# A change to a kernel

A Trainium2 kernel in raw Bass. Each change is traced through the code before it is run; then its result is given, and at the end why.

## The inputs

From the reference program:

~~~python
D_MODEL = 2048
BATCH = 1
SEQ = 256
DEPTH = 1
DEC_BATCH = 8
DEC_SEQ = 4
PAST_LEN = 256
PAGE_SIZE = 128
HEAD_DIM = 128
N_HEADS_TOTAL = D_MODEL // HEAD_DIM
N_HEADS_B = N_HEADS_TOTAL // 2
N_GROUPS_A = N_HEADS_TOTAL - N_HEADS_B
W_B = N_HEADS_B * HEAD_DIM
W_A = N_GROUPS_A * HEAD_DIM
D_MIX = W_A + W_B
CHUNK = 128
MOBA_BLOCK = 256
MOBA_TOPK = 3
MOBA_GATHER_ROWS = 64
NUM_BUCKETS = 32
MAX_DISTANCE = 1024
CONV_W = 3
D_FF = ((8 * D_MODEL // 3 + 127) // 128) * 128
ALPHA = (2 * DEPTH) ** 0.25
BETA = (8 * DEPTH) ** -0.25
LN_EPS = 1e-5
NEG_INF = -1e30
kernel_name = 'hymba_gmlp_moba_convffn_decoder_step'
_drawn_inputs = setup_inputs
def setup_inputs(seed: int = 0) -> dict:
    key = jax.random.key(seed)
    ks = jax.random.split(key, 32)
    f32 = jnp.float32
    n_pages = PAST_LEN // PAGE_SIZE
    n_used = DEC_BATCH * n_pages
    n_phys = n_used + max(1, n_used // 4)
    def nrm(k, shape, s):
        return jax.random.normal(k, shape, f32) * s
    page_table = jax.random.permutation(ks[0], n_phys)[:n_used].reshape(DEC_BATCH, n_pages).astype(jnp.int32)
    return {
        'x_prompt': nrm(ks[1], (BATCH, SEQ, D_MODEL), 1.0),
        'x_sample': nrm(ks[2], (DEC_BATCH, DEC_SEQ, D_MODEL), 1.0),
        'cache_k': nrm(ks[3], (DEPTH, n_phys, PAGE_SIZE, N_HEADS_B, HEAD_DIM), 1.0),
        'cache_v': nrm(ks[4], (DEPTH, n_phys, PAGE_SIZE, N_HEADS_B, HEAD_DIM), 1.0),
        'state_ffn_conv': nrm(ks[5], (DEPTH, DEC_BATCH, CONV_W - 1, 2 * D_FF), 1.0),
        'page_table': page_table,
        'c_prompt': nrm(ks[6], (BATCH, D_MODEL), 1.0),
        'c_sample': nrm(ks[7], (DEC_BATCH, D_MODEL), 1.0),
        'w_ada': nrm(ks[8], (DEPTH, D_MODEL, 6 * D_MODEL), 0.5 * D_MODEL ** -0.5),
        'b_ada': nrm(ks[9], (DEPTH, 6 * D_MODEL), 0.02),
        'w_in': nrm(ks[10], (DEPTH, D_MODEL, 3 * W_B + 2 * W_A), D_MODEL ** -0.5),
        'ln_sgu_g': 1.0 + nrm(ks[11], (DEPTH, W_A), 0.1),
        'ln_sgu_b': nrm(ks[12], (DEPTH, W_A), 0.02),
        'w_s': nrm(ks[13], (DEPTH, N_GROUPS_A, CHUNK, CHUNK), CHUNK ** -0.5),
        'b_s': 1.0 + nrm(ks[14], (DEPTH, N_GROUPS_A, CHUNK), 0.1),
        'rel_bias': nrm(ks[15], (NUM_BUCKETS, N_HEADS_B), 0.5),
        'norm_a_g': 1.0 + nrm(ks[16], (DEPTH, W_A), 0.1),
        'norm_b_g': 1.0 + nrm(ks[17], (DEPTH, W_B), 0.1),
        'w_out': nrm(ks[18], (DEPTH, D_MIX, D_MODEL), BETA * D_MIX ** -0.5),
        'ln1_g': 1.0 + nrm(ks[19], (DEPTH, D_MODEL), 0.1),
        'ln1_b': nrm(ks[20], (DEPTH, D_MODEL), 0.02),
        'w_up': nrm(ks[21], (DEPTH, D_MODEL, 2 * D_FF), D_MODEL ** -0.5),
        'w_conv': nrm(ks[22], (DEPTH, CONV_W, 2 * D_FF), CONV_W ** -0.5),
        'b_conv': nrm(ks[23], (DEPTH, 2 * D_FF), 0.02),
        'w_down': nrm(ks[24], (DEPTH, D_FF, D_MODEL), BETA * D_FF ** -0.5),
        'ln2_g': 1.0 + nrm(ks[25], (DEPTH, D_MODEL), 0.1),
        'ln2_b': nrm(ks[26], (DEPTH, D_MODEL), 0.02),
    }
def setup_inputs(seed=0):
    import zlib
    import numpy as np
    out = dict(_drawn_inputs(seed))
    spreads = {}
    factors = {'ln_sgu_b': 2.905,
     'b_s': 6.115,
     'norm_a_g': 5.522,
     'norm_b_g': 5.584,
     'ln1_b': 2.878,
     'b_conv': 8.0,
     'ln2_b': 2.907}
    for name, (base, spread) in spreads.items():
        noise = np.random.default_rng([zlib.crc32(name.encode()), seed]).standard_normal(out[name].shape)
        drawn = base * np.exp(spread * noise) if base else spread * noise
        out[name] = __import__('jax').numpy.asarray(drawn.astype(out[name].dtype))
    for name, factor in factors.items():
        out[name] = (out[name] * factor).astype(out[name].dtype)
    return out
~~~

## The kernel

This version passes the check below. Parts that the changes do not touch are left out, as marked.

~~~python
import math
from contextlib import ExitStack
import concourse.bass as bass
import numpy as np
from concourse import mybir
F32 = mybir.dt.float32
F32R = mybir.dt.float32r
I32 = mybir.dt.int32
ALU = mybir.AluOpType
ACT = mybir.ActivationFunctionType
AX = mybir.AxisListType
P = 128
D = 2048
# ... lines 14 to 21 left out
KT = D // P
# ... lines 23 to 34 left out
RING = 4
# ... lines 36 to 44 left out
TD_IN, TD_OUT = 0, 3 * 40
TD_UP = [3 * 48, 3 * 60, 3 * 72]
# ... lines 47 to 54 stand in the diff
C_ID, C_TRI, C_M32, C_MP, C_MN, C_BD = 0, 128, 256, 512, 544, 576
C_ALL = 608
# ... lines 57 to 80 left out
class Steps:
    def __init__(self, eng, sem):
        self.eng, self.sem, self.n, self.it, self.per, self.start = eng, sem, 0, None, 0, 0
    def link(self, ins):
        self.n += 1
        ins.then_inc(self.sem, 1)
        self.eng.wait_ge(self.sem, self.n if self.it is None else self.it * self.per + self.n)
    def enter(self, it, per):
        self.it, self.per, self.start = it, per, self.n
    def leave(self, iterations):
        assert self.n - self.start == self.per, (self.n - self.start, self.per)
        self.n += self.per * (iterations - 1)
        self.it = None
def decoder_layer_program(nc, io, n_phys):
    with ExitStack() as ctx:
        base = (nc.sbuf_base + 31) // 32 * 32
        ctx.enter_context(nc.sbuf_tensor("arena", [P, SBUF_BYTES // 4], F32))
        top = 0
        def place(name, shape, dt=F32, over=None):
            nonlocal top
            size = (4 * int(np.prod(shape[1:])) + 31) // 32 * 32
            offset = top if over is None else over
            if over is None:
# ... lines 104 to 106 left out
        T = KT * ROWS
        xT, _ = place("xT", [P, T])
        hH, o_h = place("hH", [P, T], F32R)
        hL, _ = place("hL", [P, T], F32R)
        modT, _ = place("modT", [P, 96 * MODS])
        vec, _ = place("vec", [P, V_ALL])
        cst, _ = place("cst", [P, C_ALL])
        ones, _ = place("ones", [P, P])
        cT, _ = place("cT", [P, KT * 32])
        raw, _ = place("raw", [P, RING * SLAB])
        wH, _ = place("wH", [P, RING * SLAB], F32R)
        wL, _ = place("wL", [P, RING * SLAB], F32R)
        ada, _ = place("ada", [P, RING * 1024])
        adaS, _ = place("adaS", [P, 512])
        past, _ = place("past", [P, 2 * FT * 16])
        wsT, o_ws = place("wsT", [P, HEADS * P])
        bd, o_bd = place("bd", [SAMP, HEADS * SAMP])
        small, _ = place("small", [P, 160])
        cw, _ = place("cw", [P, 16])
        pages, _ = place("pages", [1, 16], I32)
        S4, o_s4 = place("S4", [P, 4 * ROWS])
        RN, _ = place("RN", [P, 2 * ROWS], over=o_s4)
# ... lines 129 to 134 left out
        mix, _ = place("mix", [P, 32 * ROWS], F32R, over=o_proj)
        H32, _ = place("H32", [P, 4 * ROWS], over=o_v)
        hot, _ = place("hot", [BUCKETS + 1, REL_N], over=o_vn)
        rbias, _ = place("rbias", [BUCKETS + 1, HEADS], over=o_vn + 1568)
        bvec, _ = place("bvec", [HEADS, 2 * REL_N], over=o_vn + 1632)
        RR, _ = place("RR", [P, 2 * ROWS], over=o_vas)
        VA, _ = place("VA", [P, 2 * 1024], over=o_va)
        Tm, _ = place("Tm", [P, 2 * 512], over=o_s4)
        Lp, _ = place("Lp", [P, 2 * 384], over=o_va)
        Pp, _ = place("Pp", [P, 2 * 384], over=o_va + 3072)
        PTp, _ = place("PTp", [P, 2 * 384], over=o_va + 6144)
        TB, _ = place("TB", [P, HEADS * 256], over=o_h)
        BS, _ = place("BS", [P, 1024], over=o_h + 8192)
        Ls, _ = place("Ls", [P, 2 * ROWS], over=o_h + 8192)
        SBi, _ = place("SBi", [P, 2 * ROWS], over=o_h + 12288)
        E4, _ = place("E4", [P, 2 * TOK], over=o_h + 14592)
        Qm, _ = place("Qm", [P, 2 * 256], over=o_h + 14624)
        PTs, _ = place("PTs", [P, 4 * P], over=o_h + 16672)
        PN, _ = place("PN", [SAMP, 2 * P], over=o_h + 18720)
        KV, _ = place("KV", [P, 2 * 2048], over=o_h + 20480)
        SG, _ = place("SG", [P, 1024], over=o_h + 28672)
        SH, _ = place("SH", [P, 1024], over=o_h + 32768)
        PTm, _ = place("PTm", [P, 2 * 512], over=o_ws)
        OS, _ = place("OS", [P, 2 * P], over=o_bd)
        top = region
        ffH, _ = place("ffH", [P, 16 * ROWS], F32R)
        ffL, _ = place("ffL", [P, 16 * ROWS], F32R)
        U, _ = place("U", [P, 4 * UW])
        CV, o_cv = place("CV", [P, 4 * CW])
        SA, o_sa = place("SA", [P, 2 * CW])
        Ff, _ = place("Ff", [P, 2 * ROWS])
        E, _ = place("E", [P, 2 * FT * 18])
        DG, _ = place("DG", [P, 6 * P], over=o_cv)
        H2, _ = place("H2", [P, 4 * ROWS], over=o_sa)
        ps = ctx.enter_context(nc.psum_tensor("ps", [P, 8, 512], F32))
        bias_rows = nc.dram_tensor("bias_rows", [2 * HEADS, REL_N], F32, kind="Internal").ap()
        ident = cst[:, C_ID:C_ID + P]
        def sem(name):
            return ctx.enter_context(nc.semaphore(name))
# ... lines 174 to 179 left out
        ada_used = sem("ada_used")
        bank_full = [sem(f"bank_full{i}") for i in range(8)]
# ... lines 182 to 186 left out
        adaS_ready = sem("adaS_ready")
# ... lines 188 to 208 left out
        JOBS = {}
        def take(pe, job, bank, it=0, per=0):
            if taken[bank]:
                pe.wait_ge(bank_free[bank], taken[bank] + it * per)
            JOBS[job] = (bank, done[bank], taken[bank], per)
            taken[bank] += 1
            return ps[:, bank, :]
        def fill(ins, job):
            done[JOBS[job][0]] += 1
            ins.then_inc(bank_full[JOBS[job][0]], 1)
        def filled(eng, job, it=0):
            bank, n, _, per = JOBS[job]
            eng.wait_ge(bank_full[bank], n + 1 + it * per)
            return ps[:, bank, :]
        def release(ins, job):
            ins.then_inc(bank_free[JOBS[job][0]], 1)
        def released(eng, job, it=0):
            bank, _, n, per = JOBS[job]
            eng.wait_ge(bank_free[bank], n + 1 + it * per)
# ... lines 228 to 254 left out
        def _(pe):
            def products(s, i, rhs_hi, rhs_lo, banks, first, last, ktiles=2, taking=None):
                pe.wait_ge(split_done, s + 1)
                n = len(banks)
                for kk in range(ktiles):
                    for t in range(n):
                        w = (i % RING) * SLAB + (kk * n + t) * P
                        start, stop = first and kk == 0, last and kk == ktiles - 1
                        if start:
                            taking(t)
                        out = ps[:, banks[t], 0:ROWS]
# ... lines 266 to 272 left out
            def ada_slab(a, slot, turn, k, copies, bank=6):
                if k == 0 and not (isinstance(copies, int) and copies == 0):
                    pe.wait_ge(adaS_ready, copies)
                pe.wait_ge(ada_in[slot], turn * 16 + 16)
                for c in range(4):
                    o = slot * 1024 + 256 * c
# ... lines 279 to 287 stand in the diff
            pe.wait_ge(small_in, 16 * 2)
            pe.wait_ge(bias_in, 32)
            b = take(pe, "bias", 5)
            fill(nc.tensor.matmul(b[0:HEADS, 0:REL_N], rbias[:, :], hot[:, :], start=True, stop=True), "bias")
            pe.wait_ge(c_silu, 1)
            for k in range(ADA_STEPS):
                ada_slab(k, k % RING, k // RING, k, 0)
            ada_turn(0, ("turn", 0))
            def w_in_quarter(kg, it, loop):
                pe.wait_ge(h_ready, kg + 1)
                for i in range(IN_STEPS):
                    g, half = divmod(i, 2)
                    banks = [(4 * g + t) % 5 for t in range(4)]
                    def rhs(src):
                        def at(kk):
                            if loop:
                                return src[:, bass.ds((kg * 4 + 2 * half + kk) * ROWS, ROWS)]
                            return tile(src, kg * 4 + 2 * half + kk)
                        return at
# ... lines 307 to 317 stand in the diff
                taken[bank] += 2 * 8
# ... lines 319 to 329 stand in the diff
                    job, n = ("v", r, hg), P if r < 2 else SAMP
                    b = take(pe, job, 3 * hg + r)
                    for h in range(4):
                        mm = nc.tensor.transpose(b[0:n, h * P:(h + 1) * P], tile(proj, 16 + 4 * hg + h, r * P, r * P + n), ident)
                    fill(mm, job)
            pe.wait_ge(gelu_ready, 1)
            for r in range(3):
                for hg in range(2):
                    job, n = ("va", r, hg), P if r < 2 else SAMP
                    b = take(pe, job, 3 * hg + r)
# ... lines 340 to 346 stand in the diff
                    job = ("gate", c, gg)
                    b = take(pe, job, 2 * c + gg)
                    for g in range(4 * gg, 4 * gg + 4):
# ... lines 350 to 364 stand in the diff
                mm = nc.tensor.matmul(b[32 * hq:32 * hq + 32, hh * SAMP:(hh + 1) * SAMP], tile(proj, h, SEQ, ROWS),
                                      tile(proj, 8 + h, SEQ, ROWS), start=True, stop=True)
            fill(mm, "S new")
            take(pe, "S past 0", 6)
            take(pe, "S past 1", 7)
            def scores(h):
                b = take(pe, ("S", h), h % 2)
                q, k = lambda lo, hi: tile(proj, h, lo, hi), lambda lo, hi: tile(proj, 8 + h, lo, hi)
                nc.tensor.matmul(b[:, 0:P], q(0, P), k(0, P), start=True, stop=True)
                fill(nc.tensor.matmul(b[:, P:3 * P], q(P, 2 * P), k(0, 2 * P), start=True, stop=True), ("S", h))
            def past_scores(n):
                pe.wait_ge(kv_in[n % 2], 32 * (n // 2 + 1))
                pe.wait_ge(qm_ready, n + 1)
                for h in range(HEADS):
                    hh, hq = divmod(h, 4)
                    keys = KV[:, (n % 2) * 2048:(n % 2 + 1) * 2048].rearrange("p (g h c) -> p g h c", g=PAGES, h=HEADS)[:, :, h, :]
                    mm = nc.tensor.matmul(ps[32 * hq:32 * hq + 32, 6 + hh, 0:PAST], Qm[:, (n % 2) * 256 + h * 32:(n % 2) * 256 + (h + 1) * 32],
                                          keys, start=(n == 0), stop=(n == NSEQ - 1))
                mm.then_inc(kv_used, 1)
            def sum_squares(a, bank):
                pe.wait_ge(sq_ready, a + 1)
                job, k0 = ("sum a", 16) if a == 0 else ("sum b", 8)
                b = take(pe, job, bank)
                for k in range(8):
                    mm = nc.tensor.matmul(b[:, 0:ROWS], ones[:, :], tile(proj, k0 + k), start=(k == 0), stop=(k == 7))
                fill(mm, job)
            scores(0)
            for h in range(HEADS):
# ... lines 393 to 407 stand in the diff
                fill(nc.tensor.matmul(b[:, P:2 * P], Vrm[:, 1024 + h * P:1024 + (h + 1) * P], PTp[:, o + 2 * P:o + 3 * P],
                                      start=False, stop=True), ("PV", h))
            def out_slabs(first, last):
                for n in range(first, last):
                    g, j = divmod(n, 4)
                    if g == 0:
# ... lines 414 to 420 stand in the diff
                for kt in range(2):
                    mm = nc.tensor.transpose(b[:, (2 * hh + kt) * P:(2 * hh + kt + 1) * P], Ls[:, hh * ROWS + kt * P:hh * ROWS + (kt + 1) * P], ident)
            fill(mm, "s PT")
            b = take(pe, "s PN", 5)
# ... lines 425 to 427 left out
            take(pe, "O 0", 0)
            take(pe, "O 1", 1)
            for n in range(NSEQ):
                pe.wait_ge(kv_in[n % 2], 32 * (4 + n // 2 + 1))
                pe.wait_ge(ptm_ready, n + 1)
                for kt in range(2):
                    for h in range(HEADS):
                        hh, hq = divmod(h, 4)
                        o = (n % 2) * 512 + ((2 * hh + kt) * 4 + hq) * 32
                        mm = nc.tensor.matmul(ps[32 * hq:32 * hq + 32, hh, 0:P], PTm[:, o:o + 32],
# ... lines 438 to 440 left out
                if n:
                    out_slabs(1 + n, 2 + n)
            released(pe, "s PN")
            for h in range(HEADS):
                hh, hq = divmod(h, 4)
                mm = nc.tensor.matmul(ps[32 * hq:32 * hq + 32, hh, 0:P], PN[0:SAMP, hh * P + 32 * hq:hh * P + 32 * hq + 32],
# ... lines 447 to 450 left out
            out_slabs(9, 11)
            released(pe, "O 0")
            released(pe, "O 1")
            b = take(pe, "OT", 4)
            nc.tensor.transpose(b[:, 0:P], OS[:, 0:P], ident)
            fill(nc.tensor.transpose(b[:, P:2 * P], OS[:, P:2 * P], ident), "OT")
            out_slabs(11, 13)
            sum_squares(1, 5)
            out_slabs(13, 16)
            def turn_rows(g, ln):
                pe.wait_ge(s4_ready, 4 * ln + g + 1)
                for r, bank in enumerate((4, 5, 7)):
                    n = P if r < 2 else SAMP
                    b = take(pe, ("rows", ln, g, r), bank)
# ... lines 465 to 467 left out
            def spread_rows(ln):
                pe.wait_ge(diag_ready, ln + 1)
                for j in range(2):
                    b = take(pe, ("ln", ln, j), 4 + j)
# ... lines 472 to 476 left out
            for g in range(4):
                for j in range(4):
                    if g == 0:
                        pe.wait_ge(m_split, 8 + 2 * j + 2)
                    products(S_OUT + 16 + 4 * g + j, j, lambda kk: mix_hi(8 + 2 * j + kk), lambda kk: mix_lo(8 + 2 * j + kk),
                             range(4), j == 0, j == 3, taking=lambda t: take(pe, ("out", g, t), t))
# ... lines 483 to 486 left out
            def up_group(s, i0, job, it, per, halves=2, units=None):
                banks = [0, 1, 2, 3] if halves == 2 else [0, 2]
                for j in range(8):
                    pe.wait_ge(h2_ready, j // 2 + 1)
                    products(s + j, i0 + j, lambda kk: tile(hH, 2 * j + kk), lambda kk: tile(hL, 2 * j + kk),
# ... lines 492 to 498 stand in the diff
            for ph in range(3):
                if ph == 0:
# ... lines 501 to 507 stand in the diff
                    with pe.Fori(0, 4) as g:
                        up_group(g * 8 + S_UP[0] + 32, 0, ("up", 0, "c"), g, 1)
                    after_loop(range(4), 1, 4)
                else:
                    with pe.Fori(0, UP_GROUPS[ph]) as g:
                        up_group(g * 8 + S_UP[ph], 0, ("up", ph), g, 1)
                    after_loop(range(4), 1, UP_GROUPS[ph])
                if ph == 2:
                    up_group(S_UP[2] + 40, 0, ("up tail",), 0, 0, halves=1)
                if ph < 2:
                    with pe.Fori(0, 4) as g:
                        for j in range(8):
                            pe.wait_ge(ff_ready, GROUPS_BEFORE[ph] + j + 1)
                            products(g * 8 + S_DN[ph] + j, j, lambda kk: tile(ffH, 2 * j + kk), lambda kk: tile(ffL, 2 * j + kk),
                                     range(4), j == 0, j == 7, taking=lambda t: take(pe, ("down", ph, t), t, g, 1))
                    after_loop(range(4), 1, 4)
                else:
                    for g in range(4):
                        for j in range(6):
                            if g == 0:
                                pe.wait_ge(ff_ready, GROUPS_BEFORE[2] + j + 1)
                            products(S_DN[2] + 6 * g + j, 6 * g + j, lambda kk: tile(ffH, 2 * j + kk),
                                     lambda kk: tile(ffL, 2 * j + kk), range(4), j == 0, j == 5, ktiles=2 if j < 5 else 1,
                                     taking=lambda t: take(pe, ("down", 2, g, t), t))
# ... lines 532 to 536 left out
        def _(sp):
# ... lines 538 to 542 left out
            def load_ada(a, slot):
                if not isinstance(a, int) or a >= RING:
                    sp.wait_ge(ada_used, a - RING + 1)
                src = io["w_ada"][bass.ds(a, 1), :, :].rearrange("a p c -> (a p) c") if not isinstance(a, int) else io["w_ada"][a, :, :]
                sp.dma_start(ada[:, slot * 1024:(slot + 1) * 1024], src).then_inc(ada_in[slot], 16)
            for k in range(ADA_STEPS):
                if k >= 13:
                    load(k - 13, io["w_in"], k - 13, k - 13)
                load_ada(k, k % RING)
            load(AHEAD, io["w_in"], AHEAD, AHEAD)
            with sp.Fori(0, 3) as kg:
                for i in range(1, IN_STEPS + 1):
                    if i <= ADA_STEPS:
                        for a in (2 * i - 2, 2 * i - 1):
                            load_ada(kg * 32 + (A_IN + a), a % RING)
                    s = kg * IN_STEPS + (i + AHEAD)
# ... lines 559 to 573 stand in the diff
                load(S_UP[0] + j, io["w_up"], j, j)
            with sp.Fori(0, 2) as u:
                for i in range(16):
                    load(u * 16 + (S_UP[0] + i + AHEAD), io["w_up"], u * 16 + (i + AHEAD), (i + AHEAD) % RING)
                    load_ada(u * 16 + (A_UP + i), i % RING)
# ... lines 579 to 599 left out
        def _(act):
            def eps_col(i):
                return small[:, 140 + i:141 + i]
            def hi(s, n4, slot, cols=SLAB):
# ... lines 604 to 606 left out
                o = slot * SLAB
                nc.scalar.activation(wH[:, o:o + cols], raw[:, o:o + cols], ACT.Copy).then_inc(hi_done, 1)
# ... lines 609 to 619 stand in the diff
            act.dma_start(cT[:, :], io["cT"][:, :]).then_inc(c_in, 16)
            act.dma_start(xT[:, 0:4 * ROWS], io["xT"][:, 0:4 * ROWS]).then_inc(x_in, 16)
# ... lines 622 to 626 left out
            ada_copy(0, A_IN)
            h_hi(0)
            hi_ahead(0, 0, 0)
            with act.Fori(0, 3) as kg:
                for i in range(1, IN_STEPS + 1):
                    hi_ahead(kg * IN_STEPS, kg * 5, i)
                    if i == ADA_STEPS + 1:
                        h_hi(kg + 1)
                    if i == ADA_STEPS:
                        ada_copy(kg + 1, kg * 32 + (A_IN + 32), parts=2)
# ... lines 637 to 643 stand in the diff
                nc.scalar.activation(v, v, ACT.Gelu_apprx_tanh).then_inc(gelu_ready, 1)
            for hg in range(2):
                for r in range(2):
                    b = filled(act, ("v", r, hg))
                    release(nc.scalar.activation(Vrm[:, r * 1024 + hg * 512:r * 1024 + (hg + 1) * 512], b, ACT.Copy), ("v", r, hg))
# ... lines 649 to 655 left out
                b = filled(act, job)
                release(nc.scalar.activation(RR[:, a * ROWS:(a + 1) * ROWS], b[:, 0:ROWS], ACT.Sqrt, scale=1.0 / 1024, bias=eps_col(0)), job)
# ... lines 658 to 664 stand in the diff
                    act.wait_ge(logit_ready, h + 1)
                    o = (h % 2) * 384
# ... lines 667 to 670 left out
                if h:
# ... lines 672 to 674 left out
                    release(nc.scalar.activation(PTp[:, o:o + 384], b[:, 0:384], ACT.Copy), ("PT", g))
                    b = filled(act, ("PV", g))
                    release(nc.scalar.activation(tile(proj, g, 0, SEQ), b[:, 0:SEQ], ACT.Copy), ("PV", g))
                if h == 1:
                    root(0)
                if 4 <= h < 8:
                    mix_hi_at(2 * h - 8)
# ... lines 682 to 687 stand in the diff
                                         bias=small[:, 58 + hh:59 + hh], accum_out=small[:, 60 + hh:61 + hh])
            e.then_inc(s_exp, 1)
# ... lines 690 to 692 left out
            release(nc.scalar.activation(PTs[:, :], b, ACT.Copy), "s PT")
# ... lines 694 to 696 left out
            release(nc.scalar.activation(tiles(proj, 0, 8, SEQ, ROWS), b[:, 0:256].rearrange("p (h c) -> p h c", h=8), ACT.Copy), "OT")
# ... lines 698 to 709 left out
            def copy_sum(g, ln):
                act.wait_ge(s4_ready, 4 * ln + g + 1)
                nc.scalar.activation(tiles(xT, 4 * g, 4), tiles(S4, 0, 4), ACT.Copy).then_inc(s4_copied, 1)
# ... lines 713 to 717 left out
            def normalise(ln, scale_at, bias_at):
# ... lines 719 to 722 left out
                release(nc.scalar.activation(RN[:, 0:ROWS], b[:, 0:ROWS], ACT.Copy), ("ln", ln, 0))
# ... lines 724 to 734 left out
            for b4 in range(4):
# ... lines 736 to 738 left out
                for t in range(4):
                    s, c = (SC2 + 4 * b4 + t) * MODS, (SH2 + 4 * b4 + t) * MODS
# ... lines 741 to 745 left out
                nc.scalar.activation(tiles(hH, 4 * b4, 4), tiles(H2, 0, 4), ACT.Copy).then_inc(h2H, 1)
                affine(b4)
            def up_rows(G, job, it, s_last, td, halves=2):
# ... lines 749 to 752 left out
                for n, t in enumerate(banks):
# ... lines 754 to 758 left out
                    nc.scalar.activation(U[:, o + 2:o + 2 + SEQ], ps[:, t, 0:SEQ], ACT.Copy)
                    release(nc.scalar.activation(spread(U[:, o + SEQ + 4:o + SEQ + 5], [TOK + 2, NSEQ], [1, TOK]),
                                                 ps[:, t, SEQ:ROWS].rearrange("p (n t) -> p n t", t=TOK), ACT.Copy), (job, t))
            def up_silu(G, gg, halves=2):
# ... lines 763 to 766 left out
                nc.scalar.activation(tiles(ffH, gg * 2, halves), tiles(Ff, 0, halves), ACT.Copy).then_inc(ffH_ready, 1)
            for ph in range(3):
                s0, td, G0 = S_UP[ph], TD_UP[ph], GROUPS_BEFORE[ph]
                if ph == 0:
                    with act.Fori(0, 2) as u:
# ... lines 772 to 778 stand in the diff
                            if i % 8 == 0:
                                up_silu(u * 2 + half, u * 2 + half)
                    s1, count, G1st, job, td = s0 + 32, 4, 4, ("up", 0, "c"), td + 12
                else:
                    s1, count, G1st, job = s0, UP_GROUPS[ph], G0, ("up", ph)
# ... lines 784 to 790 left out
                if ph == 2:
                    for i in range(1, 9):
                        s = S_UP[2] + 40 + i + AHEAD
                        if i == 8:
                            up_rows(G0 + 5, ("up tail",), 0, S_UP[2] + 47, td + 15, halves=1)
# ... lines 796 to 818 left out
        def _(dve):
# ... lines 820 to 825 left out
            def mod_finish(job, bases, it=0, gate=False):
                def entries(t, base_tile, n, at=0):
                    if isinstance(base_tile, int):
                        return t[:, at + base_tile * n:at + (base_tile + 4) * n]
                    return t[:, bass.ds(base_tile * n + at, 4 * n)]
                b = filled(dve, job, it)
                for q, base_tile in enumerate(bases):
                    src = spread(b[:, 64 * (q % 2) + 256 * (q // 2):64 * (q % 2) + 256 * (q // 2) + 1], [32, 2], [P, 2], [1, MODS])
                    ins = vec_tt(spread(entries(modT, base_tile, MODS), [2 * MODS, 2], [MODS, 2], [1, MODS]), src,
                                 spread(entries(vec, base_tile, 1, V_ADA), [2, 2], [1, 2], [0, MODS]), ALU.add)
                release(ins, job)
                released(dve, job, it)
                if gate:
                    for base_tile in bases:
                        v = entries(modT, base_tile, MODS)
                        ins = vec_ts(v, v, 1.0 / ALPHA, None, ALU.mult)
                    steps.link(ins)
# ... lines 843 to 849 left out
            def h_lo(kg):
                dve.wait_ge(hH_ready, kg + 1)
                vec_tt(tiles(hL, kg * 4, 4), tiles(H32, 0, 4), tiles(hH, kg * 4, 4).bitcast(F32), ALU.subtract).then_inc(h_ready, 1)
            for bank in range(5):
                dve.sem_inc(bank_free[bank], 1)
# ... lines 855 to 861 left out
            for scale_at in (V_ADA + 16, V_ADA + SC2):
# ... lines 863 to 869 left out
            mod_finish(("turn", 0), (0, 16))
# ... lines 871 to 875 left out
            def w_in_quarter(kg, it, loop):
                for i in range(1, IN_STEPS + 1):
                    if i % 2 == 0:
                        lo(kg * IN_STEPS + (i + AHEAD), (i + AHEAD) % RING)
                    if i == ADA_STEPS + 2 and loop:
                        h_lo(kg + 1)
                    if i % 2:
                        g = i // 2
                        for t in range(4):
                            if t < 3:
                                dve.wait_ge(tile_done, kg * 30 + (TD_IN + 3 * g + t + 1))
                            else:
                                dve.wait_ge(used, kg * IN_STEPS + (i + 1))
                            k = 4 * g + t
                            release(vec_tt(tile(proj, k), ps[:, k % 5, 0:ROWS], tile(proj, k), ALU.add), ("in", loop, k))
                        lo(kg * IN_STEPS + (i + AHEAD), (i + AHEAD) % RING)
                    if i == ADA_STEPS:
                        if loop:
# ... lines 894 to 900 stand in the diff
                w_in_quarter(kg, kg, True)
                steps.leave(3)
# ... lines 903 to 910 left out
            for hg in range(2):
                b = filled(dve, ("v", 2, hg))
                release(nc.vector.tensor_copy(Vn[:, hg * 512:(hg + 1) * 512], b[0:SAMP, :]), ("v", 2, hg))
            for r in range(3):
                n = P if r < 2 else SAMP
                for hg in range(2):
                    b = filled(dve, ("va", r, hg))
                    ins = nc.vector.bn_stats(small[0:n, 12 * r + 6 * hg:12 * r + 6 * hg + 6], b[0:n, :])
# ... lines 919 to 923 left out
            for r in range(3):
                n = P if r < 2 else SAMP
                dst = VA[:, r * 1024:(r + 1) * 1024] if r < 2 else VAs[:, :]
                for hg in range(2):
                    b = filled(dve, ("va", r, hg))
                    ins = vec_ts(dst[:, hg * 512:(hg + 1) * 512], b[0:n, :], small[0:n, 36 + 2 * r:37 + 2 * r],
                                 small[0:n, 42 + r:43 + r], ALU.subtract, ALU.mult)
                    release(ins, ("va", r, hg))
# ... lines 932 to 935 left out
            for c in range(2):
                for gg in range(2):
                    b = filled(dve, ("gate", c, gg))
                    release(vec_tt(Tm[:, gg * 512:(gg + 1) * 512], b, BS[:, gg * 512:(gg + 1) * 512], ALU.add), ("gate", c, gg))
                for gg in range(2):
                    released(dve, ("gate", c, gg))
                    u = tiles(proj, 24 + 4 * gg, 4, c * P, (c + 1) * P)
                    ins = vec_tt(u, u, Tm[:, gg * 512:(gg + 1) * 512].rearrange("p (g t) -> p g t", g=4), ALU.mult)
                steps.link(ins)
            b = filled(dve, "gate decode")
            release(vec_tt(spread(Tm[:, 0:1], [SAMP, HEADS], [TOK, NSEQ], [1, TOK]), spread(b[:, 0:1], [SAMP, HEADS], [TOK, NSEQ], [1, TOK]),
                           spread(BS[:, 0:1], [P, HEADS], [0, NSEQ], [1, TOK]), ALU.add), "gate decode")
            released(dve, "gate decode")
# ... lines 949 to 961 left out
            own_queries(1)
            steps.link(vec_tt(sbn, sbn, spread(cst[:, C_MN:C_MN + 1], [0, 2], [TOK, NSEQ], [1, TOK]), ALU.add))
# ... lines 964 to 970 stand in the diff
                return spread(vec[:, at:at + KT], [1, KT], [0, MODS])
            def fold_norm():
                steps.link(vec_tt(all_mods(0), all_mods(SC2), columns(V_B1), ALU.mult))
                vec_tt(all_mods(SH2), all_mods(SH2), all_mods(0), ALU.add)
                steps.link(vec_tt(all_mods(SC2), all_mods(SC2), columns(V_G1), ALU.mult))
# ... lines 976 to 1016 left out
            for hh in range(2):
                release(vec_stt(Ls[:, hh * ROWS:hh * ROWS + PAST], ps[:, 6 + hh, 0:PAST], SCALE, SBi[:, hh * ROWS:hh * ROWS + PAST],
# ... lines 1019 to 1024 stand in the diff
                ins = vec_ts(Ls[:, hh * ROWS:(hh + 1) * ROWS], Ls[:, hh * ROWS:(hh + 1) * ROWS], small[:, 60 + hh:61 + hh], None, ALU.mult)
# ... lines 1026 to 1033 left out
            def accumulate_out(g):
                for t, bank in enumerate(OUT_BANKS):
                    tile_filled(t, TD_OUT + 3 * g, S_OUT + 4 * g + 3)
                    n, x = G1 + 4 * g + t, tile(xT, 4 * g + t, 0, SEQ)
                    vec_tt(by_seq(tiles(S4, t, 1, SEQ, ROWS), 1), by_seq(ps[:, bank:bank + 1, SEQ:ROWS], 1), mods(n, 1)[1], ALU.mult)
                    release(vec_stt(x, ps[:, bank, 0:SEQ], modT[:, n * MODS:n * MODS + 1], x, ALU.mult, ALU.add), ("out a", g, t))
# ... lines 1040 to 1080 left out
            def residual(g, ln, job, gate_tile, td, s_last):
                if ln or g:
                    dve.wait_ge(s4_copied, 4 * ln + g)
                for t in range(4):
                    tile_filled(t, td, s_last)
                    n = gate_tile + 4 * g + t
                    vec_tt(by_seq(tiles(S4, t, 1, SEQ, ROWS), 1), by_seq(ps[:, t:t + 1, SEQ:ROWS], 1), mods(n, 1)[1], ALU.mult)
# ... lines 1088 to 1241 left out
        def _(pool):
# ... lines 1243 to 1290 left out
            def group(G, job, it, halves=2):
                pool.wait_ge(conv_ready, G * 2 + 2)
                for pair, first in ((0, G * 2), (1, G * 2 + FT)):
                    copy(spread(U[:, 2 * pair * UW + SEQ + 2:2 * pair * UW + SEQ + 3], [UW, halves], [TOK + 2, NSEQ], [1, 2]),
                         spread(flat(past, first, 16, halves), [16, halves], [2, NSEQ], [1, 2]))
                    ins = copy(cw[:, 8 * pair:8 * pair + 4 * halves], flat(taps, first, 4, halves))
                ins.then_inc(past_ready, 1)
                for pair, first in ((0, G * 2), (1, G * 2 + FT)):
                    for t in range(2 * pair, 2 * pair + halves):
                        released(pool, (job, t), it)
                    e = flat(E, first, 18, halves)
# ... lines 1302 to 1307 left out
            with pool.Fori(0, 2) as u:
                group(u * 2, ("up", 0, "a"), u)
                group(u * 2 + 1, ("up", 0, "b"), u)
            with pool.Fori(0, 4) as g:
                group(g + 4, ("up", 0, "c"), g)
            for ph in (1, 2):
                with pool.Fori(0, UP_GROUPS[ph]) as g:
                    group(g + GROUPS_BEFORE[ph], ("up", ph), g)
            group(GROUPS_BEFORE[2] + 5, ("up tail",), 0, 1)
# ... lines 1317 to 1328 left out
def kernel(**inputs):
# ... lines 1330 to 1337 left out
    w_in = a["w_in"][0].reshape(KT, P, D_IN, P)
    w_in_s = f(np.stack([w_in[4 * kg + 2 * half:4 * kg + 2 * half + 2, :, 4 * g:4 * g + 4].transpose(1, 0, 2, 3).reshape(P, -1)
                         for kg in range(4) for g in range(IN_GROUPS) for half in range(2)]))
# ... lines 1341 to 1347 left out
    up_tiles = [[16 * ph + 2 * gg, 16 * ph + 2 * gg + 1, FT + 16 * ph + 2 * gg, FT + 16 * ph + 2 * gg + 1]
                for ph in range(3) for gg in range(UP_GROUPS[ph])]
# ... lines 1350 to 1355 left out
    w_ada = a["w_ada"][0]
    units = [[slice(512 * u, 512 * u + 512), slice(D + 512 * u, D + 512 * u + 512)] for u in range(4)] + \
# ... lines 1358 to 1364 stand in the diff
    col = lambda v: v.reshape(-1, P).T
    taps = np.concatenate([a["w_conv"][0], a["b_conv"]], 0).reshape(4, 2 * FT, P).transpose(2, 1, 0).reshape(P, -1)
# ... lines 1367 to 1374 left out
    arrays = {
        "xT": rows_t(a["x_prompt"], a["x_sample"]),
        "cT": f(c.T.reshape(KT, P, 32).transpose(1, 0, 2).reshape(P, -1)),
# ... lines 1378 to 1388 left out
    outs = {"yT": [P, KT * ROWS], "kvT": [P, 16 * ROWS], "va": [SAMP, 1024], "tails": [P, 2 * FT * 18]}
# ... lines 1390 to 1397 left out
    y_p, y_s = rows_of(np.asarray(r["yT"]), KT)
# ... lines 1399 to 1407 left out
~~~

## The check

Each version is built for the chip and then run in the instruction-level simulator with its race detector on. The run must end, and the outputs must be finite and agree with the reference within bounds. A version can fail by a data race, a semaphore race, a deadlock, NaN or inf, wrong values, a read of memory that it has not written, or a refusal by the build. The simulator fills memory that was never written with NaN and refuses most reads of bytes that still belong to an earlier tile. The race detector takes semaphore waits and drains, with what follows from them, as order. Queue order serves between TensorE's matmuls and transposes, except in the row-tile case below; on another engine it does not order a compute instruction's write after an earlier compute instruction's read, whatever the distance. It also counts as data races, when nothing orders them, two engines on one PSUM bank and 32-partition quadrant, reads included; two matmuls from different row tiles of one tiling mode into one bank and quadrant; and two Pool instructions in which different Q7 cores both read or both write the same 16 partitions, the cores being counted from each operand's start partition. A wait on an engine's compute instruction covers its earlier compute instructions. Most reads of SBUF or PSUM bytes last written under another tensor's name are refused, padding included.

## Change 1, to the kernel above

~~~diff
--- before.py
+++ after.py
@@ -47,8 +47,9 @@
 TD_DN = [3 * 56, 3 * 68, 3 * 77 + 1]
 GROUPS_BEFORE = [0, 8, 16]
 ADA_STEPS = 16
-ADA_PAIRS = [(1, 6), (2, 7), (3, 8), (4, 5)]
-A_IN, A_MID, A_UP = 16, 144, 160
+ADA_PAIRS = [(1, 6), (2, 7), (3, 8)]
+ADA_SINGLES = [9, 4, 5, 10, 11]
+A_IN, A_LAST, A_GATE, A_UP = 16, 112, 128, 160
 G1, SH2, SC2, G2 = 32, 48, 64, 80
 V_ADA, V_G1, V_B1, V_NA, V_NB, V_G2, V_B2, V_CONV = 0, 96, 112, 128, 136, 144, 160, 176
 V_ALL = V_CONV + 4 * 2 * FT
@@ -279,9 +280,9 @@
                     mm = nc.tensor.matmul(ps[32 * c:32 * c + 32, bank, 0:256], cT[:, 32 * k:32 * k + 32],
                                           ada[:, o:o + 256], start=(k == 0), stop=(k == ADA_STEPS - 1))
                 mm.then_inc(ada_used, 1)
-            def ada_turn(copies, job, it=0, per=0, parts=1):
+            def ada_turn(copies, job, it=0, per=0, parts=1, bank=7):
                 pe.wait_ge(adaS_ready, copies + 1)
-                b = take(pe, job, 7, it, per)
+                b = take(pe, job, bank, it, per)
                 for j in range(2 * parts):
                     mm = nc.tensor.transpose(b[:, j * P:(j + 1) * P], adaS[:, j * P:(j + 1) * P], ident)
                 fill(mm, job)
@@ -307,11 +308,14 @@
                     products(kg * IN_STEPS + i, i, rhs(hH), rhs(hL), banks, half == 0, half == 1,
                              taking=lambda t: take(pe, ("in", loop, 4 * g + t), banks[t], it, 8))
                     if i < ADA_STEPS:
-                        for part in range(2):
-                            a = 2 * i + part
-                            ada_slab(kg * 32 + (A_IN + a), a % RING, kg * 8 + (A_IN + a) // RING, i, kg + 1, 5 + part)
+                        if loop:
+                            for part in range(2):
+                                a = 2 * i + part
+                                ada_slab(kg * 32 + (A_IN + a), a % RING, kg * 8 + (A_IN + a) // RING, i, kg + 1, 5 + part)
+                        else:
+                            ada_slab(A_LAST + i, i % RING, (A_LAST + i) // RING, i, 4)
                     if i == ADA_STEPS:
-                        ada_turn(kg + 1, ("turn in", loop), it, 1, parts=2)
+                        ada_turn(kg + 1, ("turn in", loop), it, 1, parts=2 if loop else 1)
             with pe.Fori(0, 3) as kg:
                 w_in_quarter(kg, kg, True)
             for bank in range(5):
@@ -319,11 +323,10 @@
             taken[7] += 2
             done[7] += 2
             w_in_quarter(3, 0, False)
-            slabs = iter(range(ADA_STEPS))
-            def ada_slabs(n):
-                for _ in range(n):
-                    k = next(slabs)
-                    ada_slab(A_MID + k, k % RING, (A_MID + k) // RING, k, 5)
+            def ada_slabs(unit, first, last):
+                for k in range(first, last):
+                    a = A_GATE + ADA_STEPS * (unit - 4) + k
+                    ada_slab(a, k % RING, a // RING, k, unit + 1, 6 if unit == 4 else 5)
             pe.wait_ge(proj_ready, 1)
             for hg in range(2):
                 for r in range(3):
@@ -340,7 +343,7 @@
                     for h in range(4):
                         mm = nc.tensor.transpose(b[0:n, h * P:(h + 1) * P], tile(proj, 32 + 4 * hg + h, r * P, r * P + n), ident)
                     fill(mm, job)
-                    ada_slabs(1)
+                    ada_slabs(4, 2 * r + hg, 2 * r + hg + 1)
             for c in range(2):
                 pe.wait_ge(va_ready, c + 1)
                 for gg in range(2):
@@ -350,15 +353,15 @@
                         mm = nc.tensor.matmul(b[:, (g % 4) * P:(g % 4 + 1) * P], VA[:, c * 1024 + g * P:c * 1024 + (g + 1) * P],
                                               wsT[:, g * P:(g + 1) * P], start=True, stop=True)
                     fill(mm, job)
-                    ada_slabs(2)
+                    ada_slabs(4, 6 + 4 * c + 2 * gg, 8 + 4 * c + 2 * gg)
             pe.wait_ge(va_ready, 3)
             b = take(pe, "gate decode", 4)
             for g in range(HEADS):
                 mm = nc.tensor.matmul(b[:, g * SAMP:(g + 1) * SAMP], VAs[0:SAMP, g * P:(g + 1) * P],
                                       bd[0:SAMP, g * SAMP:(g + 1) * SAMP], start=True, stop=True)
             fill(mm, "gate decode")
-            ada_slabs(2)
-            ada_turn(5, ("turn", 9))
+            ada_slabs(4, 14, 16)
+            ada_turn(5, ("turn", 4))
             b = take(pe, "S new", 3)
             for h in range(HEADS):
                 hh, hq = divmod(h, 4)
@@ -393,15 +396,16 @@
                 if h + 1 < HEADS:
                     scores(h + 1)
                 if h == 1:
-                    sum_squares(0, 5)
+                    sum_squares(0, 4)
                 past_scores(h)
+                ada_slabs(5, 2 * h, 2 * h + 2)
                 pe.wait_ge(prob_ready, h + 1)
                 b = take(pe, ("PT", h), 2 + h % 2)
                 for j in range(3):
                     o = (h % 2) * 384 + j * P
                     mm = nc.tensor.transpose(b[:, j * P:(j + 1) * P], Pp[:, o:o + P], ident)
                 fill(mm, ("PT", h))
-                b = take(pe, ("PV", h), 4 + h % 2)
+                b = take(pe, ("PV", h), 4)
                 released(pe, ("PT", h))
                 o = (h % 2) * 384
                 nc.tensor.matmul(b[:, 0:2 * P], Vrm[:, h * P:(h + 1) * P], PTp[:, o:o + 2 * P], start=True, stop=False)
@@ -414,7 +418,9 @@
                         pe.wait_ge(m_split, 2 * j + 2)
                     products(S_OUT + n, n, lambda kk: mix_hi(2 * j + kk), lambda kk: mix_lo(2 * j + kk), OUT_BANKS, j == 0, j == 3,
                              taking=lambda t: take(pe, ("out a", g, t), OUT_BANKS[t]))
-            out_slabs(0, 2)
+            out_slabs(0, 1)
+            ada_turn(6, ("turn", 5), bank=4)
+            out_slabs(1, 2)
             pe.wait_ge(s_prob, 1)
             b = take(pe, "s PT", 4)
             for hh in range(2):
@@ -492,7 +498,7 @@
                              banks, j == 0, j == 7, taking=lambda t: take(pe, (job, banks[t]), banks[t], it, per))
                     if units is not None:
                         k = i0 + j
-                        ada_slab(units * 16 + (A_UP + k), k % RING, units * 4 + (A_UP + k) // RING, k, units + 6)
+                        ada_slab(units * 16 + (A_UP + k), k % RING, units * 4 + (A_UP + k) // RING, k, units + 7)
             def after_loop(banks, per, iterations):
                 for bank in banks:
                     taken[bank] += per * (iterations - 1)
@@ -501,7 +507,7 @@
                     with pe.Fori(0, 2) as u:
                         up_group(u * 16 + S_UP[0], 0, ("up", 0, "a"), u, 2, units=u)
                         up_group(u * 16 + S_UP[0] + 8, 8, ("up", 0, "b"), u, 2, units=u)
-                        ada_turn(u + 6, ("turn up",), u, 1)
+                        ada_turn(u + 7, ("turn up",), u, 1)
                     after_loop(range(4), 2, 2)
                     after_loop([7], 1, 2)
                     done[7] += 1
@@ -559,15 +565,14 @@
                     load(s, io["w_in"], s, (i + AHEAD) % RING)
             for i in range(1, IN_STEPS + 1):
                 if i <= ADA_STEPS:
-                    for a in (2 * i - 2, 2 * i - 1):
-                        load_ada(A_IN + 96 + a, a % RING)
+                    load_ada(A_LAST + i - 1, (i - 1) % RING)
                 s = 3 * IN_STEPS + i + AHEAD
                 if s < S_OUT:
                     load(s, io["w_in"], s, s % RING)
                 else:
                     load(s, io["w_out"], s - S_OUT, s % RING)
-            for k in range(ADA_STEPS):
-                load_ada(A_MID + k, k % RING)
+            for k in range(2 * ADA_STEPS):
+                load_ada(A_GATE + k, k % RING)
             for s in range(S_OUT + 4, S_UP[0]):
                 load(s, io["w_out"], s - S_OUT, s % RING)
             for j in range(3):
@@ -609,11 +614,11 @@
             def hi_ahead(s0, n0, i, end=None, cols=SLAB):
                 j = i + AHEAD
                 hi(s0 + j, n0 + j // RING, j % RING, cols)
-            def ada_copy(copies, upto, parts=1, rows_turned=0):
+            def ada_copy(copies, upto, parts=1, bank=6, turned=None):
                 act.wait_ge(ada_used, upto)
                 if not isinstance(copies, int) or copies > 0:
-                    act.wait_ge(bank_full[7], copies + rows_turned)
-                nc.scalar.activation(adaS[:, 0:256 * parts].rearrange("p (a c) -> p a c", a=parts), ps[:, 7 - parts:7, 0:256], ACT.Copy).then_inc(adaS_ready, 1)
+                    act.wait_ge(bank_full[7], copies if turned is None else turned)
+                nc.scalar.activation(adaS[:, 0:256 * parts].rearrange("p (a c) -> p a c", a=parts), ps[:, bank + 1 - parts:bank + 1, 0:256], ACT.Copy).then_inc(adaS_ready, 1)
             def h_hi(kg):
                 act.wait_ge(h32_ready, kg + 1)
                 nc.scalar.activation(tiles(hH, kg * 4, 4), tiles(H32, 0, 4), ACT.Copy).then_inc(hH_ready, 1)
@@ -637,7 +642,7 @@
             for i in range(1, IN_STEPS + 1):
                 hi_ahead(3 * IN_STEPS, 15, i)
                 if i == ADA_STEPS:
-                    ada_copy(4, A_MID, parts=2)
+                    ada_copy(4, A_GATE)
             act.wait_ge(proj_ready, 1)
             for k in (32, 24):
                 v = proj[:, k * ROWS:(k + 8) * ROWS]
@@ -658,7 +663,7 @@
             def mix_hi_at(k):
                 act.wait_ge(m_ready, k // 4 + 1)
                 nc.scalar.activation(mix_hi(k), mixed(k), ACT.Copy, scale=vec[:, V_NA + k:V_NA + k + 1]).then_inc(mH_ready, 1)
-            ada_copy(5, A_UP)
+            ada_copy(5, A_GATE + 16)
             act.wait_ge(va_stored, 16)
             for h in range(HEADS + 1):
                 if h < HEADS:
@@ -682,6 +687,7 @@
                     mix_hi_at(2 * h - 7)
             def out_step(n):
                 hi_ahead(S_OUT, S_OUT // 4, n)
+            ada_copy(6, A_UP, bank=5)
             act.wait_ge(s_logit, 1)
             for hh in range(2):
                 e = nc.scalar.activation(Ls[:, hh * ROWS:(hh + 1) * ROWS], Ls[:, hh * ROWS:(hh + 1) * ROWS], ACT.Exp,
@@ -772,7 +778,7 @@
                         for i in range(1, 17):
                             half = i // 8 - 1
                             if i == 16:
-                                ada_copy(u + 6, u * 16 + (A_UP + 16), rows_turned=4)
+                                ada_copy(u + 7, u * 16 + (A_UP + 16), turned=u + JOBS[("turn up",)][1])
                             if i % 8 == 0:
                                 up_rows(u * 2 + half, ("up", 0, "ab"[half]), u, u * 16 + (s0 + i - 1), u * 6 + (td + 3 * half))
                             hi_ahead(u * 16 + s0, u * 4 + s0 // 4, i)
@@ -894,7 +900,7 @@
                             mod_finish(("turn in", loop), (kg * 4 + 4, kg * 4 + 20, kg * 8 + SH2, kg * 8 + (SH2 + 4)), it)
                             modulate(H32, xT, kg * 4 + 20, kg * 4 + 4, kg * 4 + 4, h32_ready)
                         else:
-                            mod_finish(("turn in", loop), (G1, G1 + 4, G1 + 8, G1 + 12), it, gate=True)
+                            mod_finish(("turn in", loop), (SC2 + 8, SC2 + 12), it)
             lo(AHEAD, AHEAD)
             with dve.Fori(0, 3) as kg:
                 steps.enter(kg, 1)
@@ -964,7 +970,7 @@
             b = filled(dve, "S new")
             release(vec_stt(spread(Ls[:, PAST:PAST + 1], [ROWS, 2], [1, SAMP]), spread(b[:, 0:1], [SAMP, 2], [1, SAMP]), SCALE,
                             spread(SBi[:, PAST:PAST + 1], [ROWS, 2], [1, SAMP]), ALU.mult, ALU.add), "S new")
-            mod_finish(("turn", 9), (SC2 + 8, SC2 + 12))
+            mod_finish(("turn", 4), (G1, G1 + 4), gate=True)
             def all_mods(k):
                 return modT[:, k * MODS:(k + KT) * MODS].rearrange("p (k c) -> p k c", k=KT)
             def columns(at):
@@ -1019,6 +1025,7 @@
                                 ALU.mult, ALU.add), f"S past {hh}")
             released(dve, "S past 1")
             nc.vector.tensor_reduce(small[:, 58:60], Ls[:, :].rearrange("p (a c) -> p a c", a=2), AX.X, ALU.max, negate=True).then_inc(s_logit, 1)
+            mod_finish(("turn", 5), (G1 + 8, G1 + 12), gate=True)
             dve.wait_ge(s_exp, 1)
             steps.link(nc.vector.reciprocal(small[:, 60:62], small[:, 60:62]))
             for hh in range(2):
@@ -1358,7 +1365,7 @@
             [[slice(2 * D + 1024 * w, 2 * D + 1024 * w + 1024)] for w in range(8)]
     ada_of = lambda u, k: np.concatenate([w_ada[tile_of(k), c] for c in units[u]], 1)
     order = [(0, k) for k in range(KT)] + [(u, k) for pair in ADA_PAIRS for k in range(KT) for u in pair] + \
-            [(u, k) for u in (9, 10, 11) for k in range(KT)]
+            [(u, k) for u in ADA_SINGLES for k in range(KT)]
     w_ada_s = f(np.stack([ada_of(u, k) for u, k in order]))
     c = np.zeros((32, D), np.float32)
     c[:1], c[1:MODS] = a["c_prompt"], a["c_sample"]
~~~

### Trace

1. Hunks in order.
- Constants: `ADA_PAIRS` loses (4, 5); `ADA_SINGLES = [9, 4, 5, 10, 11]`; `A_LAST, A_GATE` = 112, 128; `A_UP` stays 160.
- `ada_turn` gains `bank=7`.
- PE last `w_in` quarter: one slab per step into bank 6, and a one-part turn.
- `ada_slabs(unit, first, last)`: unit 4 to bank 6, unit 5 to bank 5; calls follow in va, gate and decode; the turn job is renamed ("turn", 4).
- Heads: `sum_squares(0, 4)`, two unit 5 slabs per head, every PV in bank 4.
- `out_slabs` is split, with `ada_turn(6, ("turn", 5), bank=4)` between its halves.
- Up phase: copies count u + 7.
- SP: 16 loads in the last quarter, then 32.
- ACT: `ada_copy` takes bank and turned; a new copy 6 reads bank 5; the up copy waits on `JOBS[("turn up",)][1]`.
- DVE: last-quarter bases become SC2+8 and SC2+12; turn 4 gets G1 and G1+4, turn 5 gets G1+8 and G1+12, both gated.
- Host: `order` uses `ADA_SINGLES`.

2. Does the stream order agree with the bases? Unit 0 holds slabs 0–15 and three pairs hold 16–111. Unit 9 holds 112–127, unit 4 128–143, unit 5 144–159, units 10 and 11 160–191. Unit 4+w covers columns 2D+1024w, hence mod tiles 32+8w. Unit 4 gives 32..39 = G1, G1+4; unit 5 gives 40..47; unit 9 gives 72..79 = SC2+8, SC2+12. All agree, and loop trips kg = 0, 1, 2 still take units 6, 7, 8 at 48, 56, 64.

3. Slots and turns. A_LAST, A_GATE and A_GATE+16 are multiples of 4, so `i % RING` and `k % RING` equal a % 4. Step i = 0 in the last quarter reads a = 112, slot 0, turn 28, which waits 464. SP loads 112 at its i = 1, and 127 at i = 16. Unit 4 is called with 0..5 in va (`2 * r + hg`), then 6–8, 8–10, 10–12, 12–14 in the gates, then 14–16. Unit 5 is called with 2h, 2h+2 for h = 0..7. Sixteen slabs each, so start and stop each occur once.

4. `adaS_ready` counts. Copies: initial 1, loop 2, 3, 4, last quarter 5, unit 4 → 6, unit 5 → 7, up 8 and 9. Turns wait copies+1: loop kg+2, last 5, then 6, 7, and u+8. Slabs at k = 0 wait 4 (unit 9), 5 (unit 4), 6 (unit 5), and u+7 in up. Each is reached by the copy that empties the bank or an even later one. `ada_used` thresholds are 128, 144, 160 and u*16+176, equal to the slabs issued.

5. Can `adaS` be overwritten under a transpose? Bank 7 fills are turn 0, three loop turns, last quarter, turn 4: six in all. Copy 5 waits 5 and copy 6 waits 6, so both cover the previous transposes. The unit 5 turn fills bank 4, not 7, so the first up copy cannot count it. It waits `u + JOBS[("turn up",)][1]`, the bank 7 fills before that take, which include the four `("rows", ln, g, r)` fills of ln 0 made after `ada_turn(6)` on PE. The old constants gave 6 + 4 = 10; six turns plus four rows give 10 again. MATMULs complete in program order, so reaching it covers the unit 5 transposes; u = 1 adds the first up turn.

6. Is bank 5 free when unit 5 starts at h = 0? `ada_slab` takes no bank. The last tracked user is ("va", 2, 1), read by DVE for bn_stats and for VAs. PE waits `va_ready` at 3 before "gate decode", which reads VAs, so those reads must lie behind that wait, although the increment itself is left out. The loop's ACT read of bank 5 lies behind `adaS_ready` 4. Closed by `pe.wait_ge(va_ready, 3)`.

7. Does anything break the bank 5 accumulation over the eight heads? A `first_mm` in that bank and quadrant would clear its bits. S uses 0 and 1, PT 2 and 3, past scores 6 and 7; PV and "sum a" are now in 4. Nothing else starts there. The next user, "s PN", is issued after `ada_turn(6)`, whose wait for 7 covers ACT's read of bank 5.

8. Does one bank for PV and "sum a" deadlock? At PE h = 1, "sum a" waits for the release of PV(0). ACT at h = 1 needs logits 2 (scores(1), issued at PE h = 0), PT(0) and PV(0), all filled by then. ACT releases PV(0) before `root(0)`. PV(1) then waits for root's release, whose fill precedes it on PE. At h = 4, PV(4) waits for PV(3), released in ACT iteration 4 after logits 5, from scores(4) at PE h = 3. At h = 7 the same holds. After it ("turn", 5) takes bank 4 once PV(7) is released in ACT iteration 8, and "s PT" waits for DVE's release of the turn.

9. Bank 6: unit 9 is copied as copy 5, unit 4 waits for 5, and past scores come after `ada_turn(5)`, which waits for copy 6. "S past 1" takes bank 7 after turn 4 is released. `ps[:, bank + 1 - parts:bank + 1, 0:256]` gives 6:7, 5:7 and 5:6 as needed.

10. Could DVE, now waiting for turn 5 between `s_logit` and `s_exp`, block PE? PE first does slab 0 of `out_slabs`. Banks 6 and 7, if used, were released by DVE just before. ACT's copy 6 stands ahead of its `s_logit` wait and needs only `ada_used` 160 from the heads. Slab 0 also waits `m_split` 2; its increments are in left-out lines. ACT does the corresponding `mix_hi_at(2 * h - 8)` from h = 4, inside the head loop, and nothing printed puts the split after `s_exp`. No cycle is shown.

11. SP now holds `w_out` slabs S_OUT+4 onward behind 32 ada loads. The last waits `ada_used` 156, reached at h = 5 (slabs 144..155), without those weights. The first four `w_out` slabs are loaded in the last quarter. No `w_out` load serves the heads.

12. DVE values: all SC2 is now written before `fold_norm`. The G1 halves are scaled after `released(dve, job, it)`, then linked, and `accumulate_out`, defined later, reads them. `Steps` counts itself, and the loop's link count is untouched. A one-part turn with two bases reads b columns 0..255, which two transposes fill.

13. Weighing: the riskiest new access is unit 5 accumulating in bank 5 through the heads; `va_ready` 3 closes its start and `adaS_ready` 7 its end. The residual risk is the unseen `m_split` placement against DVE's new wait. The forecast is a pass.

Verdict before the run: it passes the check (chance of passing: 86 in 100).

### Result

The version passed the check.

## Why change 1 passed

A near version failed with a data race:

~~~text
RaceCondition: Single-core race (core 0)
WRITE(ada_60) without proper synchronization with prior op READ(ada_60) which is PE instruction #2494, but this WRITE is only synchronized with PE instructions through #2489. The current op is SDMA packets on HWDGE queue of SP (qSPDynamicHW) engines 0,1,2,3,4,5,6,7,8,9,10,11,12,13,14,15 (#217 on engine 0).
Prior Instruction I-1740 :  PE Matmult wait:S[ada_in1]>=528 out=[dt.float32@ps_set+3072:[[4096, 32], [1, 256]]] in=[dt.float32@ada_60_set+1024:[[4096, 128], [1, 256]], dt.float32@cT_56_set+32:[[512, 128], [1, 32]]] start_tensor_calc=False stop_tensor_calc=False tile_size=(128, 32) tile_position=(0, 0) 
[cut]
~~~

From that version to this one:

~~~diff
--- before.py
+++ after.py
@@ -344,5 +344,5 @@
                         mm = nc.tensor.transpose(b[0:n, h * P:(h + 1) * P], tile(proj, 32 + 4 * hg + h, r * P, r * P + n), ident)
                     fill(mm, job)
-                    ada_slabs(4, 3 * hg + r, 3 * hg + r + 1)
+                    ada_slabs(4, 2 * r + hg, 2 * r + hg + 1)
             for c in range(2):
                 pe.wait_ge(va_ready, c + 1)
~~~

The risky place is the four-slot `ada` ring. The nested va loop already read it, but through an iterator in load order; now the loop variables compute the slab index. SP waits `sp.wait_ge(ada_used, a - RING + 1)`. That is a count, so it proves slab a − 4 was read only if PE consumes slabs in load order.

The loop runs r outside and hg inside. `ada_slabs(4, 2 * r + hg, 2 * r + hg + 1)` gives k = 0, 1, 2, 3, 4, 5, so slabs 128 to 133 are read in order. Load 133 goes to slot 1 and waits for 130, which here means 128 and 129 are done.

The near version's `3 * hg + r` gives k = 0, 3, 1, 4, 2, 5. The count reaches 130 after slabs 128 and 131, while 129 is still unread in slot 1.

The message fits. Its read waits `S[ada_in1]>=528`, which is 32 × 16 + 16: turn 32 of slot 1, slab 129. It reads `ada_60_set+1024`, slot 1, and writes `ps_set+3072`, bank 6. The overwriting DMA is likely load 133; the message does not name its slab.

The deciding rule comes from the code's count wait and the message. The Trainium skill's tensor engine page adds that matmuls complete in program order, so the count follows issue order.

On a chip. No chip run of this version is shown, and a pass in the simulator leaves that open.

The trace in hindsight. Step 3 decided it: unit 4 "is called with 0..5 in va", then 6–8 up to 14–16, and unit 5 with 2h, 2h+2, so consumption follows load order. Recounted, these hold. The trace did not say why that order matters; only step 11 used SP's `ada_used` wait (156 = 159 − 4 + 1), and for progress rather than for overwriting.

Among the steps resting on left-out lines are 6 (where `va_ready` is incremented), 10 (`m_split`), 5 (the row fills), 12 (the call of `fold_norm`), and 7, whose "Nothing else starts there" also needs `OUT_BANKS`, which is not printed. The pass settles the doubt about `m_split` and DVE's new wait for the simulator.

To carry over. When a change computes ring-slot indices from the variables of a nested loop and the refill waits on a plain count of reads, list the slab indices in the order the loops issue them and compare with the load order.
